# A change to a kernel

A Trainium2 kernel in raw Bass. Each change is traced through the code before it is run; then its result is given, and at the end why.

## The inputs

From the reference program:

~~~python
D_MODEL = 1024
BATCH = 1
SEQ = 256
DEPTH = 2
CHUNK = 64
N_MIXERS = 4
Q_BLOCK = 128
EPS = 1e-6
GMLP_CHUNK = 128
GMLP_WIDTH = 1024
GMLP_GROUPS = 8
GMLP_GROUP_DIM = GMLP_WIDTH // GMLP_GROUPS
DIFF_HEADS = 8
DIFF_HEAD_DIM = 64
DIFF_V_DIM = 2 * DIFF_HEAD_DIM
FOX_HEADS = 16
FOX_HEAD_DIM = 64
RNN_WIDTH = 1280
RNN_BLOCKS = 16
RNN_BLOCK_DIM = RNN_WIDTH // RNN_BLOCKS
RNN_CONV = 4
RGLRU_C = 8.0
D_FF = 2816
FFN_CONV = 3
REL_BUCKETS = 32
REL_MAX_DIST = 128
N_A = (DEPTH - 0 + N_MIXERS - 1) // N_MIXERS
N_B = (DEPTH - 1 + N_MIXERS - 1) // N_MIXERS
N_C = (DEPTH - 2 + N_MIXERS - 1) // N_MIXERS
N_D = (DEPTH - 3 + N_MIXERS - 1) // N_MIXERS
DEPTH_2 = 1
D_MIX = D_MODEL
MLA_HEADS = 8
MLA_NOPE = 64
MLA_ROPE = 32
MLA_V = 64
MLA_Q_RANK = 384
MLA_KV_RANK = 256
ROPE_BASE = 10000.0
MOBA_HEADS = 8
MOBA_HEAD_DIM = 64
MOBA_BLOCK = 256
MOBA_TOPK = 3
FFN_RES = 0.5
NEG_INF = -1e30
D_IN = sum(IN_SPLITS)
D_CAT = MLA_HEADS * MLA_V + MOBA_HEADS * MOBA_HEAD_DIM
def setup_inputs(seed=0):
    out = dict(first_inputs(seed))
    for name, value in second_inputs(seed + 1).items():
        if name != "x":
            out[name + "_2"] = value
    return out
def setup_inputs(seed=0):
    import zlib
    import numpy as np
    out = dict(_drawn_inputs(seed))
    spreads = {}
    factors = {'ffn_conv_b': 4.255,
     'ffn1_norm_2': 8.0,
     'mix_norm_2': 8.0,
     'mla_q_norm_2': 8.0,
     'mla_kv_norm_2': 8.0,
     'ffn2_norm_2': 23.134,
     'final_norm_2': 7.412}
    for name, (base, spread) in spreads.items():
        noise = np.random.default_rng([zlib.crc32(name.encode()), seed]).standard_normal(out[name].shape)
        drawn = base * np.exp(spread * noise) if base else spread * noise
        out[name] = __import__('jax').numpy.asarray(drawn.astype(out[name].dtype))
    for name, factor in factors.items():
        out[name] = (out[name] * factor).astype(out[name].dtype)
    return out
~~~

## The kernel

This version passes the check below. Parts that the changes do not touch are left out, as marked.

~~~python
import math
from contextlib import ExitStack
import concourse.bass as bass
from concourse import mybir
F32 = mybir.dt.float32
F32R = mybir.dt.float32r
I32 = mybir.dt.int32
ALU = mybir.AluOpType
ACT = mybir.ActivationFunctionType
AX_X = mybir.AxisListType.X
P = 128
T = 256
TT = T // P
D = 1024
KT = D // P
FF = 2816
NF = FF // P
W = 1024
RING = 6
EPS = 1e-6
NEG = -1.0e30
HEADS = 8
DIFF_D = 64
QD = 96
ROT = 64
Q_RANK, KV_RANK = 384, 256
# ... lines 27 to 32 stand in the diff
FFN1 = DIFF + 4 * KT
FFN2 = FFN1 + 3 * NF
MIX = FFN2 + 3 * NF
FFN3 = MIX + 32
PANELS = FFN3 + 3 * NF
STARTS = [GMLP, FFN0, DIFF, FFN1, FFN2, MIX, FFN3, PANELS]
POST = (1, 2, 3, 4)
# ... lines 40 to 47 left out
N_PAR = C_CONV + 2 * NF * 8
K_ID, K_PERM, K_MASK, K_INV = 0, P, 2 * P, 2 * P + SC
# ... lines 50 to 60 left out
def build_program(nc, io):
    with ExitStack() as ctx:
# ... lines 63 to 66 left out
        def sem(name):
            return ctx.enter_context(nc.semaphore(name))
# ... lines 69 to 72 left out
        XH = sb("x_high", [P, KT, T], F32R)
        XL = sb("x_low", [P, KT, T], F32R)
# ... lines 75 to 78 left out
        sq = sb("sq", [P, KT, T])
# ... lines 80 to 91 left out
        par = sb("par", [P, N_PAR])
        cst = sb("cst", [P, N_CST])
        ones = sb("ones", [P, P])
# ... lines 95 to 117 left out
        G = ps("G", [P, 2, 512])
        Y = ps("Y", [P, KT, T])
        Z = ps("Z", [P, 512])
        PB = ps("PB", [P, 512])
        Yb = Y[:].rearrange("p (b j) t -> p b (j t)", b=4)
        ident = cst[:, K_ID:K_ID + P]
        vg = big1[:].rearrange("p (t c) -> p t c", t=TT)
        u8 = big2[:].rearrange("p (k t) -> p k t", k=KT)
        wsT = big3[:, 0:D]
# ... lines 127 to 130 left out
        mlaV = big1[:, 1024:2048].rearrange("p (t c) -> p t c", t=TT)
        qT = big2[:].rearrange("p (e t) -> p e t", e=HEADS)
# ... lines 133 to 138 stand in the diff
        relw = otk[:].rearrange("p a b c -> p (a b c)")[0:32, 0:HEADS + REL]
        lamp = otk[:, 1, :, 0:DIFF_D]
# ... lines 141 to 143 left out
        ld = [sem(f"landed{s}") for s in range(RING)]
        hi = sem("high_split")
        lo = sem("low_split")
        used = sem("panels_used")
        x_in = [sem(f"x_in{k}") for k in range(4)]
        par_in, cst_in, ws_in, rel_in, pos_in, lam_in, out_sem = (
            sem(n) for n in ("par_in", "cst_in", "ws_in", "rel_in", "pos_in", "lam_in", "out_stored"))
        consts = sem("consts_set")
        ws_masked, rowsum_r, off_r = sem("ws_masked"), sem("rowsum_r"), sem("off_r")
        relt_ps, relt_r, rel_wr, rel_rd, bias_r = (
# ... lines 154 to 159 stand in the diff
        xr, cv0, cva, cv, ac_r, pr, hh, hl = (
            sem(n) for n in ("ffn_in", "tap2", "tap1", "conv_r", "gated", "product", "hid_high", "hid_low"))
        vg_r, mv_s, lnsd_r, vhat_r, ug_r, u_r, m_r, vp_r, s_r = (
            sem(n) for n in ("vg_r", "mean_var", "lnsd_r", "vhat_r", "ug_r", "u_r", "mixed_r", "vp_r", "s_r"))
        ah, al = sem("a_high_r"), sem("a_low_r")
        v_r, qk_r, sc_r, nm_r, ex_r, at_r, T_r, pt_r, pv_r, ov_r, ss_r, ot_r = (
            sem(n) for n in ("v_r", "qk_r", "scores_r", "negmax_r", "exp_r", "attn_r", "turned", "turned_r",
                             "pv_r", "ov_r", "ss_r", "out_turned"))
        ssd_r, on_r = sem("ssd_r"), sem("on_r")
        cu_r, csq_r, cms, cstd, cdiag, cbc, ch_r, cl_r, kr_ps, kr_r = (
            sem(n) for n in ("cu_r", "csq_r", "cms", "cstd", "cdiag", "cbc", "ch_r", "cl_r", "kr_ps", "kr_r"))
        kt_rot, qu_ps, qraw_r, qt_r, qp_r, q2_r, mq_r, mk_r, mlav_r = (
            sem(n) for n in ("kt_rot", "qu_ps", "qraw_r", "qt_r", "qp_r", "q2_r", "mq_r", "mk_r", "mlav_r"))
        ku_ps = sem("ku_ps")
        dv, pc, ac = sem("vector_chain"), sem("pool_chain"), sem("scalar_chain")
# ... lines 175 to 177 left out
        def linker(eng, s):
            n = [0]
            def link(ins):
                n[0] += 1
                ins.then_inc(s, 1)
                eng.wait_ge(s, n[0])
            return link
        Q_DONE = [(qu_ps, 1), (qu_ps, 2), (used, MIX + 20), (used, MIX + 21)]
        K_DONE = [(ku_ps, 1), (used, MIX + 22), (ku_ps, 2), (used, MIX + 23)]
        def seen_turns(a, m):
            return a if a < HEADS else HEADS + 2 * (a - HEADS) + m
        @block.sync
        def _(sp):
# ... lines 191 to 196 stand in the diff
                load(n, n)
            turns = PANELS // RING
            with sp.Fori(1, turns) as i:
                for j in range(RING):
                    sp.wait_ge(lo, i * RING + (j + 1 - RING))
                    load(i * RING + j, j)
            for n in range(turns * RING, PANELS):
                sp.wait_ge(lo, n + 1 - RING)
                load(n, n % RING)
            for k in range(4):
                sp.wait_ge(t_r, KT * len(POST) + 2 * k + 2)
                sp.dma_start(io["out"][:, 2 * k:2 * k + 2, :], u8[:, 2 * k:2 * k + 2, :]).then_inc(out_sem, 16)
            sp.wait_ge(out_sem, 64)
        @block.gpsimd
        def _(pool):
            link = linker(pool, pc)
# ... lines 213 to 217 left out
            g.memset(wsT.rearrange("p (g t) -> p g t", g=KT)[64:128, :, 0:64], 0.0).then_inc(ws_masked, 1)
# ... lines 219 to 257 left out
            def add_branch(b):
                for j in range(KT):
                    pool.wait_ge(t_r, KT * (b - 1) + j + 1)
                    g.tensor_tensor(h[:, j, :], h[:, j, :], u8[:, j, :], ALU.add).then_inc(h_r, 1)
            for b in POST:
                add_branch(b)
            pool.wait_ge(h_r, KT * len(POST))
# ... lines 265 to 273 left out
        def _(act):
# ... lines 275 to 278 left out
            def splits(first, last):
                for n in range(first, last + 1):
                    if n >= RING:
                        act.wait_ge(used, n - RING + 1)
                    split(n, n % RING, n // RING)
# ... lines 284 to 287 left out
            def stat(b, post):
                k = stat_at(b, post)
                act.wait_ge(st_ms, k + 1)
                s.activation(std[:], Z[:, 0:TT], ACT.Sqrt, bias=eps[:], scale=1.0 / D).then_inc(st_std, 1)
# ... lines 292 to 300 stand in the diff
                        act.wait_ge(x_in[j // 2], 16)
                    else:
                        act.wait_ge(h_r, KT * (b - 1) + j + 1)
# ... lines 304 to 312 stand in the diff
                    act.wait_ge(xr, f1)
                    for m in range(2):
# ... lines 315 to 317 left out
                    split_next(5)
                    act.wait_ge(cv, fc)
                    s.activation(wc[:, pf, 0, 0:T], wb[:, pf, 0, 0:T], ACT.Gelu_apprx_tanh).then_inc(ac_r, 1)
                else:
# ... lines 322 to 330 stand in the diff
                def static(f):
                    def split_next(c):
                        if base + 3 * f + c < PANELS:
                            splits(base + 3 * f + c, base + 3 * f + c)
                    c0 = C_CONV + (ph * NF + f) * 8
                    hidden(f % 2, ph * NF + f + 1, ph * NF + f + 1,
                           (lambda c: par[:, c0 + c:c0 + c + 1]) if with_conv else None, split_next)
# ... lines 338 to 340 left out
                with act.Fori(0, turns) as i:
                    for k in range(2):
                        n0 = base + 3 * (1 + k)
                        def split_next(c, n0=n0):
                            n = n0 + c
                            act.wait_ge(used, i * RING + (n - RING + 1))
                            split(None, n % RING, i + n // RING)
                        c0 = C_CONV + (ph * NF + 1 + k) * 8
                        f1 = i * 2 + (ph * NF + 2 + k)
                        hidden((1 + k) % 2, f1, f1,
                               (lambda c, c0=c0: par[:, bass.ds(i * 16 + (c0 + c), 1)]) if with_conv else None,
                               split_next)
# ... lines 353 to 363 left out
                                        accum_out=sm[:, b, 2 + m:3 + m])
                last.then_inc(ex_r, 1)
# ... lines 366 to 376 stand in the diff
                          io["lam"].to_broadcast([P, 4 * DIFF_D])).then_inc(lam_in, 16)
            act.wait_ge(consts, 1)
            act.wait_ge(par_in, 16)
# ... lines 380 to 392 stand in the diff
            for k in range(4):
                act.wait_ge(ug_r, k + 1)
# ... lines 395 to 399 left out
            for k in range(KT):
                act.wait_ge(s_r, k + 1)
                s.copy(AH[:, k, :], sq[:, k, :]).then_inc(ah, 1)
# ... lines 403 to 407 left out
            preload(ACT.Exp)
            s.activation(lams[:, 2:4], lams[:, 0:2], ACT.Exp).then_inc(lam_e, 1)
# ... lines 410 to 420 stand in the diff
                    splits(DIFF + 13 + 2 * k, DIFF + 14 + 2 * k)
                if k >= 2:
# ... lines 423 to 425 left out
                if k >= 2:
                    act.wait_ge(ov_r, k - 1)
                    for t in range(TT):
                        last = s.activation(sq[:, t, 0:P], otok[:, t, k - 2, :], ACT.Square,
# ... lines 430 to 434 left out
            for e in range(HEADS):
                act.wait_ge(ot_r, e + 1)
                s.activation(AH[:, e, :], (PB, Z)[e % 2][:, 0:T], ACT.Copy, scale=subg[:]).then_inc(ah, 1)
# ... lines 438 to 445 left out
            for k, (first, last_) in enumerate(((0, 2), (2, 4), (4, 5))):
                act.wait_ge(cu_r, k + 1)
                s.activation(csq[:, first:last_, :], craw[:, first:last_, :], ACT.Square).then_inc(csq_r, 1)
                splits(B + 7 + 2 * k, B + 8 + 2 * k) if k < 2 else None
            for k in range(5):
                g0 = (C_QN + k) if k < 3 else (C_KVN + k - 3)
                s.activation(CH[k], craw[:, k, :], ACT.Copy, scale=par[:, g0:g0 + 1]).then_inc(ch_r, 1)
# ... lines 453 to 455 left out
            s.activation(stdc[:, 2:4], Z[:, 6:8], ACT.Sqrt, bias=eps[:], scale=1.0 / KV_RANK).then_inc(cstd, 1)
            preload(ACT.Exp)
            splits(B + 12, B + 14)
            act.wait_ge(used, B + 10)
            for t in range(TT):
                s.activation(mobaV[:, t, :], Yb[:, t, :], ACT.Copy, scale=rt[:, t:t + 1]).then_inc(v_r, 1)
# ... lines 462 to 465 left out
            def raw_q(u):
# ... lines 467 to 469 left out
                s.copy(qraw[0:QD, :], G[0:QD, (7 + u) % 2, :]).then_inc(qraw_r, 1)
# ... lines 471 to 489 left out
            act.wait_ge(used, B + 24)
            for t in range(TT):
                s.activation(mlaV[:, t, :], G[:, 1 - t, :], ACT.Copy, scale=rtc[:, 2 + t:3 + t]).then_inc(mlav_r, 1)
# ... lines 493 to 507 left out
        def _(dve):
            v = nc.vector
            link = linker(dve, dv)
            def split(j):
                v.tensor_tensor(WL[:, j, :], raw[:, j, :], WH[:, j, :].bitcast(F32), ALU.subtract).then_inc(lo, 1)
            def splits(first, last):
                for n in range(first, last + 1):
                    dve.wait_ge(hi, n + 1)
                    split(n % RING)
            def stat(b, post):
                k = stat_at(b, post)
                dve.wait_ge(st_std, k + 1)
                link(v.reciprocal(rt[:], std[:]))
                for t in range(TT):
                    last = v.tensor_scalar(diag[:, t, :], ident, rt[:, t:t + 1], None, ALU.mult)
                last.then_inc(st_diag, 1)
                dve.wait_ge(st_bc, k + 1)
                link(v.tensor_copy(rbc[:], PB[:, 0:T]))
            def boundary(b):
                def low(j):
                    dve.wait_ge(xh_r, KT * b + j + 1)
                    g0 = PRE_G[b] + j
                    v.scalar_tensor_tensor(out=XL[:, j, :], in0=h[:, j, :], scalar=par[:, g0:g0 + 1],
# ... lines 531 to 540 stand in the diff
                                               in1=rbc[:], op0=ALU.mult, op1=ALU.mult).then_inc(t_r, 1)
                    elif j < KT and b > 0:
                        v.scalar_tensor_tensor(out=h[:, j, :], in0=Y[:, j, :], scalar=RESIDUAL[b],
# ... lines 544 to 551 stand in the diff
                        g0 = PRE_G[b] + j
                        v.scalar_tensor_tensor(out=u8[:, j, :], in0=h[:, j, :], scalar=par[:, g0:g0 + 1],
                                               in1=rbc[:], op0=ALU.mult, op1=ALU.mult).then_inc(t_r, 1)
            def spread(ap, n):
                return ap.unsqueeze(1).to_broadcast([ap.shape[0], n, ap.shape[1]])
            def hidden(pf, seen, f1, fc, conv, split_next):
# ... lines 558 to 564 stand in the diff
                        for m in range(2):
                            last = v.scalar_tensor_tensor(out=wb[:, pf, m, 0:T], in0=wa[:, pf, m, k:T + k],
                                                          scalar=conv(4 * m + k), in1=wb[:, pf, m, 0:T],
                                                          op0=ALU.mult, op1=ALU.add)
# ... lines 569 to 583 stand in the diff
                if with_conv:
                    v.memset(wa[:, :, :, 0:2], 0.0)
                def static(f):
                    def split_next(c):
                        if base + 3 * f + c < PANELS:
                            splits(base + 3 * f + c, base + 3 * f + c)
                    c0 = C_CONV + (ph * NF + f) * 8
                    hidden(f % 2, base + up_panel(f) + 1, ph * NF + f + 1, ph * NF + f + 1,
                           (lambda c: par[:, c0 + c:c0 + c + 1]) if with_conv else None, split_next)
                static(0)
                turns = 9 if last else 10
                with dve.Fori(0, turns) as i:
                    for k in range(2):
                        n0 = base + 3 * (1 + k)
                        def split_next(c, n0=n0):
                            n = n0 + c
                            dve.wait_ge(hi, i * RING + (n + 1))
                            split(n % RING)
# ... lines 602 to 608 left out
            def evac_qk(a, n_used, scale):
                g = a % 2 if a < HEADS else (a - 7) % 2
                dve.wait_ge(used, n_used)
                v.scalar_tensor_tensor(out=qk[:, a % 2, 0, :], in0=G[:, g, 0:T], scalar=scale, in1=rbc[:],
                                       op0=ALU.mult, op1=ALU.mult)
                v.tensor_tensor(qk[:, a % 2, 1, :], G[:, g, T:2 * T], rbc[:], ALU.mult).then_inc(qk_r, 1)
# ... lines 615 to 631 left out
            def weigh(a):
# ... lines 633 to 643 left out
                link(last)
                for q, (c0, c1) in enumerate(((0, P), (P, SC))):
                    last = v.scalar_tensor_tensor(out=wc[:, b, 0, c0:c1], in0=wb[:, b, 1, c0:c1],
                                                  scalar=lamc[:, q:q + 1], in1=wb[:, b, 0, c0:c1],
                                                  op0=ALU.mult, op1=ALU.add)
                last.then_inc(at_r, 1)
            dve.wait_ge(relt_ps, 1)
            v.tensor_copy(relt, Z[0:HEADS, 0:REL]).then_inc(relt_r, 1)
            dve.wait_ge(par_in, 16)
            dve.wait_ge(cst_in, 16)
# ... lines 654 to 680 stand in the diff
                last = v.tensor_scalar(vg[:, t, :], vg[:, t, :], lnmv[:, t, 0:1], lnr[:, t:t + 1],
                                       ALU.subtract, ALU.mult)
            last.then_inc(vhat_r, 1)
            def u_pair(k):
                dve.wait_ge(used, 10 + 2 * k)
                if k >= 2:
                    dve.wait_ge(u_r, k - 1)
                v.tensor_tensor(wa[:, k % 2, :, 0:T], G[:, k % 2, :].rearrange("p (m t) -> p m t", m=2),
# ... lines 689 to 707 left out
            def a_low(k):
                dve.wait_ge(ah, k + 1)
                v.tensor_tensor(AL[:, k, :], sq[:, k, :], AH[:, k, :].bitcast(F32), ALU.subtract).then_inc(al, 1)
            for k in range(KT):
                dve.wait_ge(u_r, k // 2 + 1)
                v.tensor_tensor(sq[:, k, :], sq[:, k, :], u8[:, k, :], ALU.mult).then_inc(s_r, 1)
# ... lines 714 to 720 left out
            link(v.tensor_tensor(lamp, lamrow[:, 0:4:2, :], lamrow[:, 1:4:2, :], ALU.mult))
            v.tensor_reduce(lams[:, 0:2], lamp, AX_X, ALU.add).then_inc(lam_s, 1)
            v.tensor_scalar(subg[:], par[:, C_SUB:C_SUB + 1], 1.0 - LAMBDA_INIT, None, ALU.mult)
            ffn(0, FFN0, True)
            dve.wait_ge(lam_e, 1)
            v.scalar_tensor_tensor(out=lams[:, 0:1], in0=lams[:, 3:4], scalar=-LAMBDA_INIT, in1=lams[:, 2:3],
                                   op0=ALU.add, op1=ALU.subtract).then_inc(lam_r, 1)
            boundary(2)
            splits(DIFF + 5, DIFF + 12)
            dve.wait_ge(bias_r, 1)
            for k in range(HEADS + 2):
                if k < HEADS:
                    evac_qk(k, DIFF + 10 + 2 * k, DIFF_D ** -0.5)
                    splits(DIFF + 13 + 2 * k, DIFF + 13 + 2 * k)
                if 1 <= k <= HEADS:
                    combine(k - 1)
                if k < HEADS:
                    splits(DIFF + 14 + 2 * k, DIFF + 14 + 2 * k)
                if k >= 2:
                    dve.wait_ge(pv_r, k - 1)
                    for t in range(TT):
                        last = v.tensor_scalar(otok[:, t, k - 2, :], Z[:, T + t * P:T + (t + 1) * P],
# ... lines 743 to 769 left out
            for k in range(3):
                dve.wait_ge(used, B + 2 * k + 2)
# ... lines 772 to 775 left out
                else:
                    v.tensor_tensor(craw[:, 4, :], G[:, 0, 0:T], rbc[:], ALU.mult)
                    v.tensor_tensor(krt[:], G[:, 0, T:2 * T], rbc[:], ALU.mult).then_inc(cu_r, 1)
# ... lines 779 to 795 left out
            v.tensor_tensor(krt[ROT:QD, :], krt[ROT:QD, :], rot[ROT:QD, :], ALU.add).then_inc(kr_r, 1)
# ... lines 797 to 810 left out
            def outs(a):
# ... lines 812 to 891 left out
        def _(pe):
            mm = nc.tensor.matmul
            def ready(n):
                pe.wait_ge(hi, n + 1)
                pe.wait_ge(lo, n + 1)
            def product(out, j, c, w, xh, xl, first, last, skip=False):
# ... lines 898 to 918 stand in the diff
                    for t in range(TT):
                        xh, xl = XH[:, k, t * P:(t + 1) * P], XL[:, k, t * P:(t + 1) * P]
                        mm(outs[t], xh, hic, start=k == 0, stop=False)
# ... lines 922 to 962 stand in the diff
                        n0 = base + 5 + 3 * k
                        gate_up(i * RING + n0, k % 2, n0)
                        down(i * RING + (n0 + 2), (n0 + 2) % RING, (1 + k) % 2, i * 2 + (ph * NF + 2 + k),
                             False, False)
                n0 = base + 3 * NF - 1
                down(n0, n0 % RING, (NF - 1) % 2, (ph + 1) * NF, False, True)
            def scores(a):
# ... lines 970 to 972 left out
                for m in range(2):
                    if a < 12:
                        out = Yb[:, 2 * b + m, :]
# ... lines 976 to 995 left out
            def weigh_values(a, m):
# ... lines 997 to 999 left out
                if a < HEADS:
                    at, vals, c0, w = wc[:, a % 2, 1, :], vg[:, :, a * P:(a + 1) * P], 0, P
# ... lines 1002 to 1004 left out
                mm(Z[:, T + c0:T + c0 + w], at[:, 0:P], vals[:, 0, :], start=True, stop=True)
                mm(Z[:, T + P + c0:T + P + c0 + w], at[:, P:2 * P], vals[:, 0, :], start=True, stop=False)
                last = mm(Z[:, T + P + c0:T + P + c0 + w], at[:, 2 * P:3 * P], vals[:, 1, :], start=False, stop=True)
                if a < HEADS or m == 1:
                    last.then_inc(pv_r, 1)
            pe.wait_ge(consts, 1)
# ... lines 1011 to 1031 stand in the diff
                                      wsT[:, g * P:(g + 1) * P], start=True, stop=True)
                        if g % 2 == 1:
                            last.then_inc(m_r, 1)
                n = GMLP + 8 + k
                tile_out(n, n % RING, G[:, (k // 2) % 2, (k % 2) * T:(k % 2 + 1) * T])
            pe.wait_ge(vp_r, 1)
            for k in range(KT):
                pe.wait_ge(al, k + 1)
                n = GMLP + 16 + k
                rows_into_y(n, n % RING, AH[:, k, :], AL[:, k, :], k == 0, k == KT - 1)
# ... lines 1042 to 1055 stand in the diff
                        pe.wait_ge(qk_r, k - 1)
# ... lines 1057 to 1062 stand in the diff
                    pe.wait_ge(v_r, 4)
                if 1 <= k <= HEADS:
# ... lines 1065 to 1067 left out
            def head_out(e):
# ... lines 1069 to 1073 left out
                for t in range(TT):
                    last = nc.tensor.transpose((PB, Z)[e % 2][:, t * P:(t + 1) * P],
                                               otok[:, t, e, :], ident)
# ... lines 1077 to 1079 left out
            for k in range(KT):
                pe.wait_ge(al, HEADS + k + 1)
                n = DIFF + 24 + k
# ... lines 1083 to 1085 left out
            post(3)
            ffn(1, FFN1, 3)
# ... lines 1088 to 1098 stand in the diff
            rows_out = [Yb[:, 0, :], Yb[:, 1, :]]
            rows_step(B + 6, 0, rows_out)
            pe.wait_ge(csq_r, 3)
            for t in range(TT):
                for c0, ks in ((4, range(3)), (6, range(3, 5))):
                    for k in ks:
# ... lines 1105 to 1119 stand in the diff
                elif j == 1:
                    pe.wait_ge(kr_r, 1)
                elif j >= 2:
                    pe.wait_ge(qk_r, HEADS + j - 1)
                for m in range(2):
                    n = B + 10 + 2 * j + m
                    tile_out(n, n % RING, G[:, (j + 1) % 2, m * T:(m + 1) * T])
            def mla_q(u):
# ... lines 1128 to 1130 left out
                elif u == 1:
# ... lines 1132 to 1134 left out
                for m in range(2):
# ... lines 1136 to 1142 left out
                    if e % 3 == 2 or e == HEADS - 1:
                        last.then_inc(used, 1)
# ... lines 1145 to 1151 left out
            def mla_k(u):
# ... lines 1153 to 1164 left out
                last.then_inc(used if u % 2 == 1 else ku_ps, 1)
            def mla_v():
# ... lines 1167 to 1177 left out
                last.then_inc(used, 1)
# ... lines 1179 to 1193 left out
            pe.wait_ge(v_r, 6)
# ... lines 1195 to 1219 left out
            out_rows(5)
            pair_out(15)
# ... lines 1222 to 1235 stand in the diff
    import numpy as np
    g, u, d = _feature_panels(gate), _feature_panels(up), _row_panels(down)
# ... lines 1238 to 1241 left out
def _mix_panels(w_in, w_uq, w_ukv, w_out):
# ... lines 1243 to 1247 left out
    pairs = np.stack([mq, mk], axis=1).reshape(8, P, W)
# ... lines 1249 to 1259 left out
def _buckets():
    import numpy as np
    rel = np.arange(REL) - (T - 1)
# ... lines 1263 to 1280 left out
def kernel(**inputs):
# ... lines 1282 to 1298 left out
    params = np.concatenate(
# ... lines 1300 to 1318 left out
    io = {k[3:]: nc.dram_tensor(k, v.shape, mybir.dt.from_np(v.dtype), kind="ExternalInput").ap()
          for k, v in arrays.items()}
    io["out"] = nc.dram_tensor("out_y", (P, KT, T), F32, kind="ExternalOutput").ap()
# ... lines 1322 to 1325 left out
~~~

## The check

Each version is built for the chip and then run in the instruction-level simulator with its race detector on. The run must end, and the outputs must be finite and agree with the reference within bounds. A version can fail by a data race, a semaphore race, a deadlock, NaN or inf, wrong values, a read of memory that it has not written, or a refusal by the build. The simulator fills memory that was never written with NaN and refuses most reads of bytes that still belong to an earlier tile.

## Change 1, to the kernel above

~~~diff
--- before.py
+++ after.py
@@ -27,6 +27,7 @@
 SC = P + T
 LAMBDA_INIT = 0.8 - 0.6 * math.exp(-0.3 * 1)
 REL = 384
+WARM = 10
 GMLP = 0
 FFN0 = GMLP + 3 * KT
 DIFF = FFN0 + 3 * NF
@@ -133,6 +134,7 @@
         kT = big3[:].rearrange("p (e t) -> p e t", e=HEADS)
         craw = wa[:].rearrange("p a b c -> p (a b c)")[:, 0:5 * T].rearrange("p (k t) -> p k t", k=5)
         csq = wb[:].rearrange("p a b c -> p (a b c)")[:, 0:5 * T].rearrange("p (k t) -> p k t", k=5)
+        sqb = sq[:].rearrange("p (b j) t -> p b (j t)", b=4)
         qrot = sq[:, 0:2, :].rearrange("p e t -> p (e t)")
         qraw = sq[:, 2:4, :].rearrange("p e t -> p (e t)")
         CR, SR, rkv = sq[:, 4, :], sq[:, 5, :], sq[:, 6, :]
@@ -154,6 +156,7 @@
             sem(n) for n in ("relt_ps", "relt_r", "rel_written", "rel_read", "bias_r"))
         pos_r, ang_r, sin_r, tab_r, dist_r = (sem(n) for n in ("pos_r", "ang_r", "sin_r", "tables_r", "dist_r"))
         lam_s, lam_e, lam_r = sem("lam_sums"), sem("lam_exp"), sem("lam_r")
+        y_bank, y_acc = sem("y_bank"), sem("y_acc")
         h_r, ysq, t_r, xh_r, xl_r, hsq = (
             sem(n) for n in ("h_r", "ysq", "t_r", "xh_r", "xl_r", "hsq"))
         st_ms, st_std, st_diag, st_bc = (sem(n) for n in ("st_ms", "st_std", "st_diag", "st_bc"))
@@ -191,6 +194,7 @@
             panels = io["panels"]
             def load(n, j):
                 sp.dma_start(raw[:, j, :], panels[n]).then_inc(ld[j], 16)
+            sp.dma_start(par[:], io["params"]).then_inc(par_in, 16)
             for k in range(4):
                 sp.dma_start(h[:, 2 * k:2 * k + 2, :], io["x"][:, 2 * k:2 * k + 2, :]).then_inc(x_in[k], 16)
             for n in range(RING):
@@ -292,9 +296,12 @@
             def boundary(b):
                 preload(ACT.Sqrt)
                 if b in POST:
-                    act.wait_ge(used, STARTS[b])
-                    for j in range(KT):
-                        s.activation(sq[:, j, :], Y[:, j, :], ACT.Square).then_inc(ysq, 1)
+                    for q in range(4):
+                        if q < 3:
+                            act.wait_ge(y_bank, 3 * (b - 1) + q + 1)
+                        else:
+                            act.wait_ge(used, STARTS[b])
+                        s.activation(sqb[:, q, :], Yb[:, q, :], ACT.Square).then_inc(ysq, 1)
                     stat(b, True)
                 for j in range(KT):
                     if b == 0:
@@ -304,9 +311,13 @@
                     if b < 7:
                         s.activation(XH[:, j, :], h[:, j, :], ACT.Copy,
                                      scale=par[:, PRE_G[b] + j:PRE_G[b] + j + 1]).then_inc(xh_r, 1)
-                    s.activation(sq[:, j, :], h[:, j, :], ACT.Square).then_inc(hsq, 1)
+                    if b == 0 and j % 2 == 1:
+                        splits(j - 1, j)
+                    if b > 0:
+                        s.activation(sq[:, j, :], h[:, j, :], ACT.Square).then_inc(hsq, 1)
                 if b == 0:
-                    splits(0, RING - 1)
+                    for j in range(KT):
+                        s.activation(sq[:, j, :], h[:, j, :], ACT.Square).then_inc(hsq, 1)
                 stat(b, False)
             def hidden(pf, f1, fc, conv, split_next):
                 if conv:
@@ -322,9 +333,9 @@
                     act.wait_ge(xr, f1)
                     s.activation(wb[:, pf, 0, 0:T], wa[:, pf, 0, 2:T + 2], ACT.Silu).then_inc(ac_r, 1)
                     split_next(5)
-                split_next(6)
                 act.wait_ge(pr, f1)
                 s.copy(AH[:, pf, :], wc[:, pf, 1, 0:T]).then_inc(hh, 1)
+                split_next(6)
                 split_next(7)
             def ffn(ph, base, with_conv):
                 last = base + 3 * NF == PANELS
@@ -366,11 +377,10 @@
             def turned_out(a, m):
                 act.wait_ge(T_r, seen_turns(a, m) + 1)
                 s.copy(wc[:, a % 2, 1 if a < HEADS else m, :], PB[:, 0:SC]).then_inc(pt_r, 1)
-            act.dma_start(par[:], io["params"]).then_inc(par_in, 16)
+            act.dma_start(relw, io["rel"]).then_inc(rel_in, 16)
             act.dma_start(cst[:], io["consts"]).then_inc(cst_in, 16)
             act.dma_start(wsT, io["w_s"]).then_inc(ws_in, 16)
             act.dma_start(bsrow, io["b_s"].to_broadcast([P, D])).then_inc(ws_in, 16)
-            act.dma_start(relw[:], io["rel"]).then_inc(rel_in, 16)
             act.dma_start(posi[:, 0:T], io["pos_row"].to_broadcast([P, T])).then_inc(pos_in, 16)
             act.dma_start(posi[:, T:T + TT], io["pos_col"]).then_inc(pos_in, 16)
             act.dma_start(lamrow[:].rearrange("p a b -> p (a b)"),
@@ -380,13 +390,13 @@
             boundary(0)
             preload(ACT.Gelu_apprx_tanh)
             act.wait_ge(st_diag, stat_at(0, False) + 1)
-            for c in range(2):
-                splits(6 if c == 0 else 9, 8 if c == 0 else 12)
-                act.wait_ge(used, 4 * c + 4)
-                for t in range(TT):
-                    s.activation(vg[:, t, c * 512:(c + 1) * 512], G[:, t, :] if c == 0 else Yb[:, t, :],
+            splits(KT, 11)
+            act.wait_ge(used, 2 * 4)
+            for t in range(TT):
+                for c in range(2):
+                    s.activation(vg[:, t, c * 512:(c + 1) * 512], Yb[:, 2 * c + t, :],
                                  ACT.Gelu_apprx_tanh, scale=rt[:, t:t + 1]).then_inc(vg_r, 1)
-            splits(13, 13)
+            splits(12, 13)
             act.wait_ge(mv_s, 1)
             s.activation(lnsd[:], lnmv[:, :, 1], ACT.Sqrt, bias=eps[:]).then_inc(lnsd_r, 1)
             preload(ACT.Gelu_apprx_tanh)
@@ -410,11 +420,11 @@
             boundary(2)
             preload(ACT.Exp)
             act.wait_ge(st_diag, stat_at(2, False) + 1)
+            splits(DIFF + 5, DIFF + 12)
+            act.wait_ge(used, DIFF + 8)
             for c in range(2):
-                splits(DIFF + 5 + 4 * c, DIFF + 8 + 4 * c)
-                act.wait_ge(used, DIFF + 4 * c + 4)
                 for t in range(TT):
-                    s.activation(vg[:, t, c * 512:(c + 1) * 512], G[:, t, :] if c == 0 else Yb[:, t, :],
+                    s.activation(vg[:, t, c * 512:(c + 1) * 512], Yb[:, 2 * c + t, :],
                                  ACT.Copy, scale=rt[:, t:t + 1]).then_inc(v_r, 1)
             for k in range(HEADS + 2):
                 if k < HEADS:
@@ -531,10 +541,16 @@
                                            in1=XH[:, j, :].bitcast(F32), op0=ALU.mult, op1=ALU.subtract)\
                         .then_inc(xl_r, 1)
                 if b in POST:
+                    dve.wait_ge(ysq, 4 * (b - 1) + 2)
+                    link(v.tensor_tensor(sqb[:, 0, :], sqb[:, 0, :], sqb[:, 1, :], ALU.add))
+                    dve.wait_ge(ysq, 4 * (b - 1) + 3)
+                    v.tensor_tensor(sqb[:, 0, :], sqb[:, 0, :], sqb[:, 2, :], ALU.add).then_inc(y_acc, 1)
                     stat(b, True)
-                elif b > 0:
-                    dve.wait_ge(used, STARTS[b])
                 for j in range(KT + 2):
+                    if b >= 5 and j in (0, 2, 4):
+                        dve.wait_ge(y_bank, 3 * (b - 1) + j // 2 + 1)
+                    elif b >= 5 and j == 6:
+                        dve.wait_ge(used, STARTS[b])
                     if j < KT and b in POST:
                         g0 = POST_G[b] + j
                         v.scalar_tensor_tensor(out=u8[:, j, :], in0=Y[:, j, :], scalar=par[:, g0:g0 + 1],
@@ -544,8 +560,8 @@
                                                in1=h[:, j, :], op0=ALU.mult, op1=ALU.add).then_inc(h_r, 1)
                     if j >= 2 and b < 7:
                         low(j - 2)
-                if b == 0:
-                    splits(0, RING - 1)
+                        if b == 0 and j % 2 == 1:
+                            splits(j - 3, j - 2)
                 stat(b, False)
                 if b == 7:
                     for j in range(KT):
@@ -558,7 +574,6 @@
                 dve.wait_ge(used, seen)
                 v.tensor_tensor(wa[:, pf, :, 2:T + 2], G[:, pf, :].rearrange("p (m t) -> p m t", m=2),
                                 spread(rbc[:], 2), ALU.mult).then_inc(xr, 1)
-                split_next(5)
                 if conv:
                     dve.wait_ge(cv0, fc)
                     for k, done in ((1, cva), (0, cv)):
@@ -569,15 +584,16 @@
                         last.then_inc(done, 1)
                         if k == 1:
                             dve.wait_ge(cva, fc)
-                    split_next(6)
+                    split_next(5)
                     dve.wait_ge(ac_r, f1)
                     v.tensor_tensor(wc[:, pf, 1, 0:T], wc[:, pf, 0, 0:T], wb[:, pf, 1, 0:T], ALU.mult).then_inc(pr, 1)
                 else:
-                    split_next(6)
+                    split_next(5)
                     dve.wait_ge(ac_r, f1)
                     v.tensor_tensor(wc[:, pf, 1, 0:T], wb[:, pf, 0, 0:T], wa[:, pf, 1, 2:T + 2], ALU.mult).then_inc(pr, 1)
                 dve.wait_ge(hh, f1)
                 v.tensor_tensor(AL[:, pf, :], wc[:, pf, 1, 0:T], AH[:, pf, :].bitcast(F32), ALU.subtract).then_inc(hl, 1)
+                split_next(6)
                 split_next(7)
             def ffn(ph, base, with_conv):
                 last = base + 3 * NF == PANELS
@@ -654,27 +670,26 @@
             boundary(0)
             dve.wait_ge(rowsum_r, 1)
             for k in range(KT):
-                r = Yb[:, 2 + k // 4, (k % 4) * P:(k % 4 + 1) * P]
+                r = G[:, k // 4, (k % 4) * P:(k % 4 + 1) * P]
                 last = v.scalar_tensor_tensor(out=off[:, k, :], in0=r, scalar=par[:, C_LNB + k:C_LNB + k + 1],
                                               in1=bsrow[:, k * P:(k + 1) * P], op0=ALU.mult, op1=ALU.add)
             last.then_inc(off_r, 1)
-            splits(6, 8)
+            splits(KT, 9)
             dve.wait_ge(pos_in, 32)
             v.tensor_scalar(posb[:, 0, :], posi[:], 12, None, ALU.arith_shift_right)
             link(v.tensor_scalar(posb[:, 1, :], posi[:], 4095, None, ALU.bitwise_and))
             v.tensor_copy(posf[:, 0, :], posi[:])
             v.tensor_copy(posf[:, 1:3, :], posb[:]).then_inc(pos_r, 1)
-            for c in range(2):
-                dve.wait_ge(vg_r, 2 * c + 2)
-                for t in range(TT):
+            splits(10, 11)
+            for t in range(TT):
+                for c in range(2):
+                    dve.wait_ge(vg_r, 2 * t + c + 1)
                     last = v.bn_stats(lnst[:, t, c, :], vg[:, t, c * 512:(c + 1) * 512])
-                if c == 0:
-                    splits(9, 12)
             link(last)
             for t in range(TT):
                 last = v.bn_aggr(lnmv[:, t, :], lnst[:, t, :, :])
             last.then_inc(mv_s, 1)
-            splits(13, 13)
+            splits(12, 13)
             dve.wait_ge(lnsd_r, 1)
             link(v.reciprocal(lnr[:], lnsd[:]))
             for t in range(TT):
@@ -898,21 +913,37 @@
                 mm(out, WH[:, j, c:c + w], xh, start=first, stop=False, skip_group_check=skip)
                 mm(out, WH[:, j, c:c + w], xl, start=False, stop=False, skip_group_check=skip)
                 return mm(out, WL[:, j, c:c + w], xh, start=False, stop=last, skip_group_check=skip)
-            def tile_out(n, j, out, b=None):
+            def tile_out(n, j, out):
                 ready(n)
                 for k in range(KT):
-                    if b is not None:
-                        pe.wait_ge(xl_r, KT * b + k + 1)
                     last = product(out, j, k * P, P, XH[:, k, :], XL[:, k, :], k == 0, k == KT - 1)
                 last.then_inc(used, 1)
-            def token_rows(n, outs, b=None):
-                for q in range(4):
-                    rows_step(n, q, outs, b)
-            def rows_step(n, q, outs, b=None):
-                ready(n + q)
-                j = (n + q) % RING
+            def squares_of(j):
+                for t in range(TT):
+                    last = mm(Z[:, t:t + 1], sq[:, j, t * P:(t + 1) * P], ones[:, 0:1],
+                              start=j == 0 and t == 0, stop=j == KT - 1, skip_group_check=True)
+                if j == KT - 1:
+                    last.then_inc(st_ms, 1)
+            def first_two(n, out0, out1, b):
+                ready(n)
+                ready(n + 1)
+                for k in range(KT):
+                    pe.wait_ge(xl_r, KT * b + k + 1)
+                    for m, out in enumerate((out0, out1)):
+                        last = product(out, (n + m) % RING, k * P, P, XH[:, k, :], XL[:, k, :],
+                                       k == 0 and m == 0, k == KT - 1, skip=True)
+                        if k == KT - 1:
+                            last.then_inc(used, 1)
+                    if k >= 1:
+                        pe.wait_ge(hsq, KT * b + k)
+                        squares_of(k - 1)
+                pe.wait_ge(hsq, KT * b + KT)
+                squares_of(KT - 1)
+            def rows_step(n, k0, outs, b=None):
+                ready(n)
+                j = n % RING
                 for k2 in range(2):
-                    k = 2 * q + k2
+                    k = k0 + k2
                     if b is not None:
                         pe.wait_ge(xl_r, KT * b + k + 1)
                     hic, loc = WH[:, j, k2 * 512:(k2 + 1) * 512], WL[:, j, k2 * 512:(k2 + 1) * 512]
@@ -922,41 +953,54 @@
                         mm(outs[t], xh, loc, start=False, stop=False)
                         last = mm(outs[t], xl, hic, start=False, stop=k == KT - 1)
                 last.then_inc(used, 1)
+            def all_rows(n, b):
+                for q in range(4):
+                    for c in range(2):
+                        rows_step(n + 2 * q + c, 2 * q, [Yb[:, 2 * c + t, :] for t in range(TT)], b)
+                    if q >= 2:
+                        for j in range(4 * q - 8, 4 * q - 4):
+                            pe.wait_ge(hsq, KT * b + j + 1)
+                            squares_of(j)
             def rows_into_y(n, j, xh, xl, first, last):
                 ready(n)
                 for k in range(KT):
                     end = product(Y[:, k, :], j, k * P, P, xh, xl, first and k % 2 == 0, last, skip=True)
+                    if last and k in (1, 3, 5):
+                        end.then_inc(y_bank, 1)
                 end.then_inc(used, 1)
-            def sums(sem_in, n0):
-                for j in range(KT):
-                    pe.wait_ge(sem_in, n0 + j + 1)
-                    for t in range(TT):
-                        last = mm(Z[:, t:t + 1], sq[:, j, t * P:(t + 1) * P], ones[:, 0:1],
-                                  start=j == 0 and t == 0, stop=j == KT - 1, skip_group_check=True)
-                last.then_inc(st_ms, 1)
             def spread_out(b, post):
                 pe.wait_ge(st_diag, stat_at(b, post) + 1)
                 for t in range(TT):
                     last = mm(PB[:, t * P:(t + 1) * P], ones[:], diag[:, t, :], start=True, stop=True)
                 last.then_inc(st_bc, 1)
+            def warm(n):
+                for _ in range(n):
+                    mm(Z[:, P:2 * P], ones[:], ident, start=True, stop=True)
             def post(b):
-                sums(ysq, KT * (b - 1))
+                pe.wait_ge(y_acc, b)
+                for q in (0, 3):
+                    if q == 3:
+                        pe.wait_ge(ysq, 4 * b)
+                    for m in range(2):
+                        for t in range(TT):
+                            last = mm(Z[:, t:t + 1], sqb[:, q, m * T + t * P:m * T + (t + 1) * P], ones[:, 0:1],
+                                      start=q == 0 and m == 0 and t == 0, stop=q == 3 and m == 1,
+                                      skip_group_check=True)
+                last.then_inc(st_ms, 1)
                 spread_out(b, True)
-            def pre_sums(b):
-                sums(hsq, KT * b)
+                warm(WARM)
             def ffn(ph, base, b):
-                def gate_up(n, g, slot0, bb=None, between=None):
-                    tile_out(n, slot0 % RING, G[:, g, 0:T], bb)
-                    if between:
-                        between()
-                    tile_out(n + 1, (slot0 + 1) % RING, G[:, g, T:2 * T])
+                def gate_up(n, g, slot0):
+                    for m in range(2):
+                        tile_out(n + m, (slot0 + m) % RING, G[:, g, m * T:(m + 1) * T])
                 def down(n, j, pf, f1, first, last):
                     pe.wait_ge(hh, f1)
                     pe.wait_ge(hl, f1)
                     rows_into_y(n, j, AH[:, pf, :], AL[:, pf, :], first, last)
-                gate_up(base, 0, base, b, lambda: pre_sums(b))
+                first_two(base, G[:, 0, 0:T], G[:, 0, T:2 * T], b)
+                tile_out(base + 2, (base + 2) % RING, G[:, 1, 0:T])
                 spread_out(b, False)
-                gate_up(base + 2, 1, base + 2)
+                tile_out(base + 3, (base + 3) % RING, G[:, 1, T:2 * T])
                 down(base + 4, (base + 4) % RING, 0, ph * NF + 1, True, False)
                 with pe.Fori(0, (NF - 2) // 2) as i:
                     for k in range(2):
@@ -1011,21 +1055,19 @@
             pe.wait_ge(rel_in, 16)
             mm(Z[0:HEADS, 0:REL], relw[:, 0:HEADS], relw[:, HEADS:HEADS + REL], start=True, stop=True)\
                 .then_inc(relt_ps, 1)
-            token_rows(GMLP, [G[:, 0, :], G[:, 1, :]], 0)
             pe.wait_ge(relt_r, 1)
-            pre_sums(0)
+            all_rows(GMLP, 0)
             pe.wait_ge(ws_masked, 1)
-            mm(Yb[:, 2, :], ones[:], wsT[:, 0:512], start=True, stop=True)
-            mm(Yb[:, 3, :], ones[:], wsT[:, 512:1024], start=True, stop=True).then_inc(rowsum_r, 1)
+            for c in range(2):
+                last = mm(G[:, c, :], ones[:], wsT[:, c * 512:(c + 1) * 512], start=True, stop=True)
+            last.then_inc(rowsum_r, 1)
             spread_out(0, False)
-            token_rows(GMLP + 4, [Yb[:, 0, :], Yb[:, 1, :]])
-            pe.wait_ge(vg_r, 2)
+            pe.wait_ge(off_r, 1)
             for k in range(KT):
                 if k >= 4 and k % 2 == 0:
                     pe.wait_ge(ug_r, k // 2 - 1)
                 if k == 4:
                     pe.wait_ge(vhat_r, 1)
-                    pe.wait_ge(off_r, 1)
                     for g in range(KT):
                         for n in range(TT):
                             last = mm(Y[:, g, n * P:(n + 1) * P], vg[:, n, g * P:(g + 1) * P],
@@ -1042,14 +1084,7 @@
             post(1)
             ffn(0, FFN0, 1)
             post(2)
-            token_rows(DIFF, [G[:, 0, :], G[:, 1, :]], 2)
-            pre_sums(2)
-            rows_out = [Yb[:, 0, :], Yb[:, 1, :]]
-            rows_step(DIFF + 4, 0, rows_out)
-            spread_out(2, False)
-            for q in range(1, 4):
-                rows_step(DIFF + 4, q, rows_out)
-            pe.wait_ge(v_r, 2)
+            all_rows(DIFF, 2)
             for k in range(HEADS + 2):
                 if k < HEADS:
                     if k >= 2:
@@ -1057,6 +1092,8 @@
                     for m in range(2):
                         n = DIFF + 8 + 2 * k + m
                         tile_out(n, n % RING, G[:, k % 2, m * T:(m + 1) * T])
+                        if k == 0 and m == 0:
+                            spread_out(2, False)
                 if k >= 2:
                     turn(k - 2, 0)
                 if k == 1:
@@ -1088,11 +1125,10 @@
             post(4)
             ffn(2, FFN2, 4)
             B = MIX
-            tile_out(B, B % RING, G[:, 0, 0:T], 5)
-            pre_sums(5)
-            tile_out(B + 1, (B + 1) % RING, G[:, 0, T:2 * T])
-            spread_out(5, False)
+            first_two(B, G[:, 0, 0:T], G[:, 0, T:2 * T], 5)
             for k in range(2, 6):
+                if k == 3:
+                    spread_out(5, False)
                 if k == 4:
                     pe.wait_ge(cu_r, 1)
                 tile_out(B + k, (B + k) % RING, G[:, (k // 2) % 2, (k % 2) * T:(k % 2 + 1) * T])
@@ -1105,15 +1141,15 @@
                         last = mm(Z[:, c0 + t:c0 + t + 1], csq[:, k, t * P:(t + 1) * P], ones[:, 0:1],
                                   start=k == ks[0], stop=k == ks[-1])
             last.then_inc(cms, 1)
-            rows_step(B + 6, 1, rows_out)
+            rows_step(B + 7, 2, rows_out)
             pe.wait_ge(cu_r, 3)
             mm(G[:, 0, 0:T], cst[:, K_PERM:K_PERM + P], krt[:], start=True, stop=True).then_inc(kr_ps, 1)
-            rows_step(B + 6, 2, rows_out)
+            rows_step(B + 8, 4, rows_out)
             pe.wait_ge(cdiag, 1)
             for t in range(4):
                 last = mm(PB[:, t * P:(t + 1) * P], ones[:], diag[:, t, :], start=True, stop=True)
             last.then_inc(cbc, 1)
-            rows_step(B + 6, 3, rows_out)
+            rows_step(B + 9, 6, rows_out)
             def moba_pair(j):
                 if j == 0:
                     pe.wait_ge(cu_r, 3)
@@ -1222,14 +1258,16 @@
             out_rows(6)
             out_rows(7)
             ffn(3, FFN3, 6)
-            pre_sums(7)
+            for k in range(KT):
+                pe.wait_ge(hsq, KT * 7 + k + 1)
+                squares_of(k)
             spread_out(7, False)
 def _feature_panels(w):
     k, n = w.shape
     return w.reshape(k // P, P, n // P, P).transpose(2, 1, 0, 3).reshape(n // P, P, k)
 def _token_panels(w):
     k, n = w.shape
-    return w.reshape(k // 256, 2, P, n // 512, 512).transpose(3, 0, 2, 1, 4).reshape(-1, P, W)
+    return w.reshape(k // 256, 2, P, n // 512, 512).transpose(0, 3, 2, 1, 4).reshape(-1, P, W)
 def _row_panels(w):
     return w.reshape(-1, P, W)
 def _ffn_panels(gate, up, down):
~~~

### Trace

1. Hunks in order.
 - Constant `WARM = 10`; view `sqb` of `sq` as 4 x 512 columns; semaphores `y_bank`, `y_acc`.
 - The `params` load moves to the sync queue; the `rel` load goes first on ACT.
 - ACT `boundary`: post squares become four bank-wide squares. For b == 0 the splits are interleaved and cover panels 0 to 7, with the squares afterwards.
 - ACT and DVE `hidden`: split point 6 moves later on both engines, and split point 5 on DVE.
 - ACT GMLP and DIFF: value rows are now read from `Yb[:, 2 * c + t, :]`; splits are regrouped.
 - DVE `boundary`: adds on `sqb`, `y_bank` waits for b >= 5, splits for b == 0.
 - DVE GMLP: row sums come from G; splits are regrouped.
 - PE: `squares_of`, `first_two`, `all_rows`, `warm` and a new `post`; `token_rows`, `sums` and `pre_sums` go.
 - PE calls in GMLP, DIFF, MIX and the tail change. `_token_panels` puts the k-pair outermost.

2. Panel order. The transpose `(0, 3, 2, 1, 4)` gives index 2q + c when there are two 512-column halves, and q when there is one. `all_rows` uses `n + 2 * q + c` with k0 = 2q; MIX uses B+6 to B+9 with k0 = 0, 2, 4, 6. These agree.

3. Post squares. `rows_into_y` with `last` increments `y_bank` at k = 1, 3, 5, three times per closing group; k = 7 increments `used`.
 - For b = 1, ACT waits 1, 2, 3, then `used` at `STARTS[1]`; for b = 4 it waits 10, 11, 12.
 - Each Y bank holds two k, and the Trainium skill (TensorE page) states that matmuls complete in program order. So bank q is final when it is read, while PE writes other banks.
 - DVE waits `ysq` 4(b-1)+2 and +3, with a link between its two dependent adds. PE waits `y_acc` b, and `ysq` 4b before q = 3.
 - ACT overwrites `sq` only after `st_ms`, which follows all of those reads. Which MIX call passes `last` stands in left-out lines.

4. Does `warm` disturb Z? It writes `Z[:, P:2 * P]` after `spread_out`, whose wait on `st_diag` follows DVE's wait on `st_std`, so ACT's read of `Z[:, 0:TT]` is over. The next reduction on PE starts with `start=True` in the same bank. `ident` and `ones` are already legal fp32 operands. No conflict arises.

5. `first_two` shares G bank 0 between two groups. Only k = 0, m = 0 has `first`; m = 1 finds its bits cleared by that start and overwrites. This is the one-`first_mm` idiom of the PSUM page. `used` rises twice, as two `tile_out` calls raised it.
 - It needs panel base+1 before `st_ms`, and `tile_out(base + 2)` comes before `spread_out`.
 - After an FFN, the last `static` with f = 21 and c = 7 reaches base + 70, which is the next base + 4, since 3 * NF = 66. That covers MIX. After GMLP, DIFF and MIX the splits stand in left-out lines.

6. GMLP's `all_rows(GMLP, 0)`: are panels 0 to 7 available before ACT blocks in `stat`?
 - ACT at j = 1, 3, 5, 7 calls `splits(0,1)`, `(2,3)`, `(4,5)`, `(6,7)`. Panel 6 waits `used` 1 and panel 7 waits `used` 2.
 - PE gets `used` 1 from panel 0, needing `xl_r` 2 and `lo` 1. DVE at j = 3 has done `low(0)`, `low(1)` and `splits(0, 1)`, so PE can advance.
 - At j = 9 DVE splits 6 and 7. ACT then issues eight squares, and PE finishes q = 2 and q = 3 and raises `st_ms`.
 - Every panel PE needs before `st_ms` was split inside the boundary, ahead of the `stat` waits.

7. The rest of GMLP.
 - PE writes the row sums into G, `spread_out(0)` runs, DVE finishes rbc and reads G into `off`. PE waits `off_r` before `tile_out` rewrites G.
 - ACT splits 8 to 11, waiting `used` 3 to 6, then reads Yb after `used` 8. The mixing matmuls rewrite Y only after `vhat_r`, which follows every `vg_r` wait.
 - `vg_r` order t, c matches DVE's `2 * t + c + 1`. Splits 12 and 13 wait `used` 7 and 8, already reached.

8. DIFF's `all_rows(DIFF, 2)`: the same question as step 6, for panels DIFF to DIFF+7.
 - What is split before boundary 2? FFN0's last split is `base + 3 * f + c` with f = 21, c = 7: FFN0 + 70 = DIFF + 4.
 - ACT's next explicit call is `splits(DIFF + 5, DIFF + 12)`, printed after `boundary(2)`, after `preload(ACT.Exp)` and after the wait on `st_diag`. DVE's `splits(DIFF + 5, DIFF + 12)` is also after its `boundary(2)`. Since `split` raises `hi` and `lo` once per panel in order, DIFF+5 cannot have been split sooner.
 - Inside `boundary`, splits are guarded by `b == 0`, so boundary 2 splits nothing.

9. PE's side, by hand.
 - q = 0 uses DIFF, DIFF+1; q = 1 uses DIFF+2, DIFF+3.
 - q = 2, c = 0 uses DIFF+4, which is ready. q = 2, c = 1 calls `rows_step(DIFF + 5, 4, ...)`, whose `ready` waits `hi` >= DIFF+6 and `lo` >= DIFF+6.
 - Both counters stand at DIFF+5. PE has not yet issued one `squares_of`: those come after c = 1 for q = 2, and `st_ms` needs j = 7, after q = 3 with DIFF+6 and DIFF+7.

10. ACT's side: `boundary(2)` does its XH copies and squares, then `stat(2, False)` waits `st_ms` >= `stat_at(2, False)` + 1. Only `squares_of(7)` on PE raises that count. DVE's `stat` waits `st_std`, which ACT raises after that same wait. So PE waits for ACT's split of DIFF+5, ACT waits for PE's `st_ms`, and DVE waits for ACT.
 - Could a split run while ACT is blocked? Both are on ACT's own stream, whose `wait_ge` precedes the later split; no other engine raises `hi`.
 - The removed code ran `token_rows(DIFF, ...)` on four panels and then `pre_sums(2)`, needing no panel past DIFF+3 before `st_ms`; the new code needs eight.

11. Remaining places. The `hidden` moves keep 5, 6, 7 order on both engines. In ACT, split 6 now follows `pr`, while DVE's split 6 follows `hh`, so ACT's copy is not held by it. The tail loop over `squares_of` waits `hsq` 57 to 64 and raises `st_ms` once.

12. Weighing. The cycle in steps 8 to 10 holds on every schedule, because it is fixed by program order and counts; it does not depend on timing. GMLP and FFN0 run before it with no fault found in the printed lines. The forecast is a deadlock at boundary 2: PE stuck on panel DIFF+5, ACT on `st_ms`, DVE on `st_std`.

Verdict before the run: it deadlocks (chance of passing: 3 in 100).

### Result

The version failed with a data race.

~~~text
PsumBankConflict: PSUM bank conflict (core 0): PE WRITE(Y) and the earlier DVE READ(Y) both use PSUM bank 3, partitions 0-31, and nothing orders them: the earlier instruction is DVE instruction #353 and engine PE is only synchronized with DVE instructions through #352.
Prior Instruction I-2008 : DVE TensorScalarPtr out=[dt.float32@big2_set+768:[[2048, 128], [1, 256]]] in=[dt.float32@Y_set+768:[[2048, 128], [1, 256]], dt.float32@par_set+27:[[470, 128], [1, 1]], dt.float32@rbc_set:[[256, 128], [1, 256]]] op0=AluOpType.mult reverse0=False op1=AluOpType.mult reverse1=False apply_transpose=False is_tensor_scalar_addr=False is_scalar_tensor_tensor=True is_tensor_tensor_scan=False negate_second_output=False  update:S[t_r]++1
Current Instruction I-4109 :  PE Matmult out=[dt.float32@Y_set+512:[[2048, 128], [1, 512]]] in=[dt.float32r@w_high_set:[[6144, 128], [1, 512]], dt.float32r@x_high_set+128:[[2048, 128], [1, 128]]] start_tensor_calc=True stop_tensor_calc=False tile_size=(128, 128) tile_position=(0, 0) 
  F
~~~

## Trying a fix

DVE #353 reads `Y[:, 3, :]` (Y_set+768) for `u8`; PE's I-4109 writes `Yb[:, 1, :]` (Y_set+512), same bank, in `all_rows(DIFF, 2)`. Its wait, `xl_r` 17, comes from `low(0)` at j = 2, before the read at j = 3. Banks 2 and 3 of `Yb`, written after `xl_r` 18, race likewise. The change moved the rows of c = 0 from G to Y. PE needs `t_r` 16 once, before the call; GMLP has no such reader. Steps 8 to 10 hold: DIFF+5 to DIFF+7 are split behind `st_ms`. DIFF+8 is a further cycle: its `tile_out` precedes `spread_out(2, False)`, while DVE splits it only after `st_bc`. Both engines must split DIFF+5 to DIFF+8 before `stat(2, False)`.

~~~diff
--- before.py
+++ after.py
@@ -319,4 +319,6 @@
                     for j in range(KT):
                         s.activation(sq[:, j, :], h[:, j, :], ACT.Square).then_inc(hsq, 1)
+                elif b == 2:
+                    splits(DIFF + 5, DIFF + 8)
                 stat(b, False)
             def hidden(pf, f1, fc, conv, split_next):
@@ -421,5 +423,5 @@
             preload(ACT.Exp)
             act.wait_ge(st_diag, stat_at(2, False) + 1)
-            splits(DIFF + 5, DIFF + 12)
+            splits(DIFF + 9, DIFF + 12)
             act.wait_ge(used, DIFF + 8)
             for c in range(2):
@@ -563,4 +565,6 @@
                         if b == 0 and j % 2 == 1:
                             splits(j - 3, j - 2)
+                if b == 2:
+                    splits(DIFF + 5, DIFF + 8)
                 stat(b, False)
                 if b == 7:
@@ -742,5 +746,5 @@
                                    op0=ALU.add, op1=ALU.subtract).then_inc(lam_r, 1)
             boundary(2)
-            splits(DIFF + 5, DIFF + 12)
+            splits(DIFF + 9, DIFF + 12)
             dve.wait_ge(bias_r, 1)
             for k in range(HEADS + 2):
@@ -1085,4 +1089,5 @@
             ffn(0, FFN0, 1)
             post(2)
+            pe.wait_ge(t_r, KT * 2)
             all_rows(DIFF, 2)
             for k in range(HEADS + 2):
~~~

The `t_r` wait puts all eight Y reads of boundary 2 before PE's first row write, and those reads need nothing more from PE. The moved splits need `used` DIFF to DIFF+3, which PE reaches with panels DIFF to DIFF+2, already split, so both cycles open. Each panel is still split once, in order. The remaining risk is a fault in MIX or a later boundary, where splits and closing rows stand partly in left-out lines. Chance of passing: 80 in 100.

The patched version passed the check.

The run confirms that the order `t_r` 16 gives and the moved splits suffice together; the split hunks were not run apart, so both deadlocks stay recounted only. The patched version was not run on a chip. The race is cured. What it gives up is some freedom of order: banks 0 and 1 of `Yb` need only `t_r` 12, yet their first products also wait for the reads of rows 4 to 7.

## Why change 1 failed

The deciding rule is from the Trainium skill's PSUM page: two engines must be kept apart by bank and quadrant, not by address. Here the addresses overlap as well: PE writes columns 512 to 1023 of Y, and DVE reads columns 768 to 1023. `xl_r` orders the operand `XL`, and covers reads of Y only as far as DVE's program order had come at the increment.

Before the change the first four panels wrote G. The last four wrote Y after `pre_sums(2)`, whose `hsq` waits follow `h_r`, which follows every `t_r` of the boundary.

A chip could be harmed in two ways. If PE's write lands first, DVE reads the new product in place of the FFN output that it needs. If the two accesses overlap in time, that page says a TensorE write and a VectorE read of one bank and quadrant together raise `PSUM_COLLISION` and can spoil the read.

The trace in hindsight. No step asked who last read Y before `all_rows(DIFF, 2)`. Step 8 put only step 6's question, whether panels are ready; step 3 checked the squares' reads of Y, not DVE's `in0=Y[:, j, :]`. Step 12 then took the deadlock as the first fault met.

The deadlock of steps 8 to 10 recounts correctly: FFN0 + 70 = DIFF + 4, and DIFF+5 was split only after `stat`. It lies later, and the failing run never reached it. The trace stopped at that cycle and did not ask about DIFF+8, which PE needs between `st_ms` and `st_bc`. The patched version has neither cycle, since it splits DIFF+5 to DIFF+8 before `stat` on both engines.

To carry over. When a matmul's output moves to another PSUM tile, list the last readers of each bank and find the wait that covers each one; a semaphore for the operand (`xl_r`) covers only reads issued before its increment.
